# A change to a kernel

A Trainium2 kernel in raw Bass. Each change is traced through the code before it is run; then its result is given, and at the end why.

## The inputs

From the reference program:

~~~python
D_MODEL = 1024
BATCH = 1
SEQ = 256
DEPTH = 2
N_HEADS = 16
HEAD_DIM = D_MODEL // N_HEADS
ATTN_W = N_HEADS * HEAD_DIM
DIL_PAIRS = ((128, 1), (512, 4), (2048, 16))
N_DIL = len(DIL_PAIRS)
BLOCK = 128
KV_RANK = 256
N_IDX_HEADS = 8
IDX_DIM = 64
TOPK_MAX = 256
N_MEM = 256
N_CROSS_HEADS = 4
CROSS_HEAD_DIM = 64
CROSS_WIDTH = N_CROSS_HEADS * CROSS_HEAD_DIM
REL_BUCKETS = 32
REL_MAX_DIST = 2048
D_FF_DENSE = 2816
N_EXPERTS = 8
TOP_K_EXPERTS = 2
D_FF_EXPERT = 3584
RMS_EPS = 1e-6
NEG_INF = -1e30
A_IN = N_DIL * ATTN_W + 2 * ATTN_W + CROSS_WIDTH
B_IN = ATTN_W + KV_RANK + N_IDX_HEADS * IDX_DIM + IDX_DIM + N_IDX_HEADS + CROSS_WIDTH
OUT_IN = ATTN_W + CROSS_WIDTH
N_EVEN = (DEPTH + 1) // 2
N_ODD = DEPTH // 2
kernel_name = "hybrid_dilated_dsa_moe_decoder"
_drawn_inputs = setup_inputs
def setup_inputs(seed: int = 0) -> dict:
    key = jax.random.key(seed)
    ks = iter(jax.random.split(key, 32))
    nrm = lambda shape, fan_in: jax.random.normal(next(ks), shape, jnp.float32) * (fan_in ** -0.5)
    gain = lambda shape: 1.0 + 0.02 * jax.random.normal(next(ks), shape, jnp.float32)
    D = D_MODEL
    return {
        "x": jax.random.normal(next(ks), (BATCH, SEQ, D), jnp.float32),
        "mem": jax.random.normal(next(ks), (BATCH, N_MEM, D), jnp.float32),
        "rel_bias": 0.2 * jax.random.normal(next(ks), (REL_BUCKETS, N_HEADS), jnp.float32),
        "mem_norm": gain((D,)),
        "final_norm": gain((D,)),
        "mixer_norm": gain((DEPTH, D)),
        "ffn_norm": gain((DEPTH, D)),
        "w_mem_kv": nrm((DEPTH, D, 2 * CROSS_WIDTH), D),
        "w_out": nrm((DEPTH, OUT_IN, D), OUT_IN),
        "even_w_in": nrm((N_EVEN, D, A_IN), D),
        "even_w_gate": nrm((N_EVEN, D, D_FF_DENSE), D),
        "even_w_up": nrm((N_EVEN, D, D_FF_DENSE), D),
        "even_w_down": nrm((N_EVEN, D_FF_DENSE, D), D_FF_DENSE),
        "odd_w_in": nrm((N_ODD, D, B_IN), D),
        "odd_kv_norm": gain((N_ODD, KV_RANK)),
        "odd_w_uk": nrm((N_ODD, KV_RANK, N_HEADS, HEAD_DIM), KV_RANK),
        "odd_w_uv": nrm((N_ODD, KV_RANK, N_HEADS, HEAD_DIM), KV_RANK),
        "odd_w_router": nrm((N_ODD, D, N_EXPERTS), D),
        "odd_w_gate": nrm((N_ODD, N_EXPERTS, D, D_FF_EXPERT), D),
        "odd_w_up": nrm((N_ODD, N_EXPERTS, D, D_FF_EXPERT), D),
        "odd_w_down": nrm((N_ODD, N_EXPERTS, D_FF_EXPERT, D), D_FF_EXPERT),
    }
def setup_inputs(seed=0):
    import zlib
    import numpy as np
    out = dict(_drawn_inputs(seed))
    spreads = {}
    factors = {'mem_norm': 4.842, 'final_norm': 2.879, 'odd_kv_norm': 3.261}
    for name, (base, spread) in spreads.items():
        noise = np.random.default_rng([zlib.crc32(name.encode()), seed]).standard_normal(out[name].shape)
        drawn = base * np.exp(spread * noise) if base else spread * noise
        out[name] = __import__('jax').numpy.asarray(drawn.astype(out[name].dtype))
    for name, factor in factors.items():
        out[name] = (out[name] * factor).astype(out[name].dtype)
    return out
~~~

## The kernel

This version passes the check below. Parts that the changes do not touch are left out, as marked.

~~~python
import math
from contextlib import ExitStack
import numpy as np
import concourse.bass as bass
from concourse import mybir
F32 = mybir.dt.float32
F32R = mybir.dt.float32r
I32 = mybir.dt.int32
U32 = mybir.dt.uint32
ALU = mybir.AluOpType
ACT = mybir.ActivationFunctionType
P = 128
D = 1024
DC = D // P
SEQ = 256
TT = SEQ // P
HEADS, HD = 16, 64
PAIRS = HEADS // 2
XPAIRS = 2
NPAIR = PAIRS + XPAIRS
# ... lines 21 to 24 left out
NBR = 3
DIL = ((128, 1), (512, 4), (2048, 16))
BUCKETS, MAX_DIST = 32, 2048
# ... lines 28 to 46 left out
LATE = PAIRS - 1
# ... lines 48 to 54 left out
def distance_buckets(n):
    half = BUCKETS // 2
# ... lines 57 to 109 left out
        last, loaded = [None] * SLOTS, [0] * SLOTS
        def add(key, slot, loads=1):
            self.at[key] = len(self.slot)
            loaded[slot] += loads
            self.previous.append(last[slot])
            self.loads.append(loaded[slot])
            last[slot] = len(self.slot)
            self.slot.append(slot)
# ... lines 118 to 144 left out
class Pair:
    def __init__(self, l, idx, par, span=None):
        self.l, self.idx, self.par = l, idx, par
        self.span = [idx] if span is None else list(span)
        self.g = 2 * idx + par
        gs = [2 * i + par for i in self.span]
        self.cross = gs[0] >= PAIRS
        self.nbr = 1 if self.cross or l else NBR
        self.kind = "cross" if self.cross else ("even", "odd")[l]
        self.mats = 1 if self.cross else self.nbr + 2
        self.gs = gs
# ... lines 156 to 159 left out
    def before(self):
        full = (NBR + 2, 3)[self.l]
        return self.value(lambda g: full * g if g <= PAIRS else full * PAIRS + g - PAIRS)
    def bank(self, m):
        full = (NBR + 2, 3)[self.l]
        g = self.gs[0]
        return 3 + ((full * g if g <= PAIRS else full * PAIRS + g - PAIRS) + m) % 2
def pair_at(l, g):
    return Pair(l, g // 2, g % 2)
def steps(l, engine, one):
    last = PAIRS // 2 - 3
    span = range(0, last + 1)
    with engine.Fori(0, last + 1) as i:
        for par in range(2):
            now = Pair(l, i, par, span)
            nxt = Pair(l, i + (par + 1) // 2, (par + 1) % 2, [k + (par + 1) // 2 for k in span])
            aft = Pair(l, i + 1, par, [k + 1 for k in span])
            one(now, nxt, aft)
    for g in range(2 * (last + 1), NPAIR):
        one(pair_at(l, g), *(pair_at(l, h) if h < NPAIR else None for h in (g + 1, g + 2)))
def build(nc, x, mem, rel_bias, gains, final_norm, consts, w_mem_kv, w_out, even_w_in, even_w_gate,
# ... lines 181 to 205 left out
    with ExitStack() as ctx:
        def sb(name, shape, dt=F32):
            return ctx.enter_context(nc.sbuf_tensor(name, shape, dt))
        def sem(name):
            return ctx.enter_context(nc.semaphore(name))
        ps = ctx.enter_context(nc.psum_tensor("ps", [P, 8, 512], F32))
# ... lines 212 to 219 left out
        XH = sb("XH", [P, TT, D])
        h_two = sb("h_two", [P, DC, 2, SEQ], F32R)
        h_hi, h_lo = h_two[:, :, 0, :], h_two[:, :, 1, :]
        m_hi = sb("m_hi", [P, NPAIR, SEQ], F32R)
        m_lo = sb("m_lo", [P, NPAIR, SEQ], F32R)
# ... lines 225 to 232 left out
        qT = sb("qT", [P, 2, NBR, SEQ])
        kT = sb("kT", [P, 2, SEQ])
        vT = sb("vT", [P, SEQ])
        vN = sb("vN", [P, TT, P])
        kx = sb("kx", [P, 2 * XPAIRS, SEQ])
        vx = sb("vx", [P, 2 * XPAIRS, TT, P])
# ... lines 239 to 250 left out
        nar = vT[0:8, :]
        ebuf = qT[0:HEADS, :, :, :].rearrange("h r b n -> h (r b n)")[:, 0:384]
# ... lines 253 to 265 left out
        qflat = qT[:, :, :, :].rearrange("p r b n -> p (r b n)")
        fgr = qflat[:, 0:512].rearrange("p (r n) -> p r n", r=2)
        fcp = (qflat[:, 768:1024], qflat[:, 1280:1536])
        diag, spread = qflat[:, 512:512 + SEQ], qflat[:, 1024:1024 + SEQ]
        fsg = z[:, 0:512].rearrange("p (r n) -> p r n", r=2)
        fh = pr[:, 0:512].rearrange("p (r n) -> p r n", r=2)
        f_hi, f_lo = c_hi, c_lo
        esg, eh = qT[:, :, :, :].rearrange("p r b n -> p (r b n)")[:, 0:WIDE], pr[:, 0:WIDE]
        e_all = h_two[:, :, :, :].rearrange("p c s n -> p (c s n)").rearrange("p (s r k n) -> p s r k n", s=2, r=2, k=WIDE // P)
        e_hi, e_lo = e_all[:, 0, :, :, :], e_all[:, 1, :, :, :]
# ... lines 276 to 281 stand in the diff
        SGT = kiT[:, :]
        lg, sel, gate_e, oh0, oh1 = (rt[:, i:i + 16].rearrange("p (t k) -> p t k", t=2)
                                     for i in (0, 16, 32, 48, 64))
        top8 = rt[:, 80:96].rearrange("p (t k) -> p t k", t=2)
        idxf = rt[:, 96:112].rearrange("p (t k) -> p t k", t=2)
        slot1 = rt[:, 112:128].rearrange("p (t k) -> p t k", t=2)
        assert COLS <= 12
        slotc = rt[:, 128:152].rearrange("p (t k) -> p t k", t=2)
# ... lines 290 to 299 left out
        s_con, s_rel, s_idn, s_gns, s_one = map(sem, ("consts_in", "rel_in", "ident_in", "gains_in", "one_ready"))
        s_x, s_mem = ([sem(f"{n}{t}_in") for t in range(TT)] for n in ("x", "mem"))
        s_e, s_eb, s_scrw, s_bias, s_bm = map(sem, ("rel_rows", "rel_rows_sb", "rows_out", "bias_in", "bias_masked"))
        s_ss, s_ms, s_sd, s_rstd, s_xh, s_ntr, s_nhi, s_nlo = map(
            sem, ("sum_squares", "mean_square", "root", "rstd", "normalised", "norm_turned", "norm_hi", "norm_lo"))
        s_nma = sem("mean_square_part")
        s_gs, s_us, s_gc, s_uc = map(sem, ("gate_summed", "up_summed", "gate_half_copied", "up_half_copied"))
        s_xrow, s_diag, s_rb, s_rbe, s_gr = map(
            sem, ("routed_rows", "rstd_diagonal", "rstd_spread", "rstd_spread_sb", "gate_scaled"))
# ... lines 309 to 318 stand in the diff
            sem, ("latent_chain", "latent_turned", "latent_hi", "latent_lo", "idx_scores", "idx_relu", "idx_added",
                  "keys_chosen", "topk_chain"))
        s_cnt, s_nar, s_lg, s_ex2, s_rch, s_sl, s_rank, s_tab = map(
            sem, ("counts_read", "narrow_sb", "logits", "gate_exp", "route_chain", "chosen", "ranked", "passes_known"))
        s_ring = [sem(f"ring_in{s}") for s in range(RING)]
        s_S, s_gat, s_ghi, s_glo, s_sgt, s_sgte = map(
            sem, ("pick_ready", "gathered", "tokens_hi", "tokens_lo", "put_turned", "putT"))
        s_added, s_turn = map(sem, ("sums_settled", "pool_turn"))
        s_im, s_idx, s_saved, s_rows, s_put, s_xback, s_now = map(
            sem, ("index_summed", "index_ready", "rows_saved", "rows_fetched", "rows_added", "x_back", "row_now_set"))
        s_silu, s_h, s_ht, s_ehi, s_elo, s_y, s_cmb, s_xadd = map(
            sem, ("silu_done", "hidden", "hidden_turned", "hidden_hi", "hidden_lo", "y_out", "combined", "x_added"))
        s_fin, s_out, s_fgin = map(sem, ("final", "stored", "final_gain_in"))
        s_yt, s_qss, s_fma, s_fms, s_fsd, s_frs, s_fg = map(
            sem, ("last_y_half", "quarter_squares", "final_mean_part", "final_mean", "final_root", "final_rstd",
# ... lines 334 to 340 left out
        def views(pair, hh):
            n0 = SEQ if pair.cross else P
            w = n0 + SEQ
            o = 512 * hh if pair.nbr == 1 else 0
            zs = zq if pair.nbr == NBR and hh else z
            return (zs[:, o:o + pair.nbr * w].rearrange("p (b s) -> p b s", b=pair.nbr),
                    pr[:, o:o + pair.nbr * w].rearrange("p (b s) -> p b s", b=pair.nbr), n0)
        def score_columns(pair, hh, t, b0, b1):
            if pair.nbr == 1:
                n0 = SEQ if pair.cross else P
# ... lines 351 to 355 left out
            else:
                src = ps[:, pair.bank(pair.nbr), hh * SEQ:(hh + 1) * SEQ]
# ... lines 358 to 360 left out
        def one_bank(pair):
            return pair.kind == "even" or pair.gs[-1] >= LATE
        def turned(pair, hh):
            return ps[:, 5 if hh == 0 or one_bank(pair) else 7, :]
        def probs(pair, hh):
            if pair.kind == "even":
                return (pn[:, 0:CAUSAL], pr[:, 0:CAUSAL])[hh]
            return pr[:, 512 * hh:512 * hh + (512 if pair.cross else CAUSAL)]
        def probs_turned(pair, hh):
            second = selm[:, :] if pair.kind == "even" else zq[:, 0:512]
# ... lines 371 to 373 left out
        def mem_bank(l, values):
            return ps[:, ((3, 4), (2, 7))[l][values], :]
# ... lines 376 to 385 left out
        def outs(split_unit, now, place):
            if isinstance(now.g, int):
# ... lines 388 to 393 left out
        def _(sp):
            def load(i, first, units, src, n=UNIT):
                prev = [U.previous[u] for u in units]
                if prev[0] is not None:
                    sp.wait_ge(s_lo, along(i, first, [p + 1 for p in prev]))
                slot = U.slot[units[0]]
                dst = raw[slot][:, 0:n].rearrange("p (c n) -> p c n", c=src.shape[1])
                sp.dma_start(dst, src).then_inc(s_raw[slot], 16)
            def mat(pair, m):
                l, g = pair.l, pair.g
                if pair.cross:
                    col = (Q_X, O_X)[l] + (g - PAIRS) * P
# ... lines 406 to 412 left out
            def stream_loads(l):
                span = range(1, PAIRS // 2)
                load_pair(pair_at(l, 0))
                load_pair(pair_at(l, 1))
                with sp.Fori(1, PAIRS // 2) as i:
                    for par in range(2):
                        load_pair(Pair(l, i, par, span))
                for key in late_units(l):
                    if key[0] == "pair":
                        load_pair(pair_at(l, key[2]))
# ... lines 423 to 427 left out
            for t in range(TT):
                sp.dma_start(XH[:, t, :], mem_d[:, t, :]).then_inc(s_mem[t], 16)
# ... lines 430 to 452 left out
            for half in range(2):
                dst = raw[U.slot[u]].rearrange("p (c n) -> p c n", c=DC)[:, :, half * HD:(half + 1) * HD]
                sp.dma_start(dst, w_in[1][:, :, O_KI:O_KI + HD]).then_inc(s_raw[U.slot[u]], 16)
# ... lines 456 to 461 left out
            def half_load(i, e):
# ... lines 463 to 469 left out
                dst = ring[s].rearrange("p (c n) -> p c n", c=src.shape[1])
                sp.dma_start(dst, src).then_inc(s_ring[s], 16)
            def half_free(i, before):
                sp.wait_ge(s_lo, before + 2 * (i - RING) + 2)
            load(0, 0, [U.at[("router", 0)]], w_router, NARROW)
            sp.wait_ge(s_at[1]["scores_read"], 2 * PAIRS + 1)
# ... lines 476 to 483 left out
            sp.wait_ge(s_at[1]["mixed"], 2 * NPAIR + 1)
# ... lines 485 to 499 left out
            for t in range(TT):
                sp.wait_ge(s_fin, 2 * t + 2)
                sp.dma_start(out_d[:, t, :], XH[:, t, :]).then_inc(s_out, 16)
            sp.wait_ge(s_out, 16 * TT)
        @block.gpsimd
        def _(pool):
# ... lines 506 to 519 left out
            def mask_pair(g, par, first):
                if not first:
                    pool.wait_ge(s_at[0]["probs"], 2 * g - 2)
                for b in range(NBR):
                    m = con[:, C_MASK + b * 256:C_MASK + (b + 1) * 256].rearrange("p (o s) -> p o s", o=1)
                    nc.gpsimd.tensor_tensor(bmp[:, par, :, b, :], bias[:, bass.ds(2 * g, 2), :],
# ... lines 526 to 528 left out
            with pool.Fori(1, PAIRS // 2) as i:
                for par in range(2):
                    mask_pair(2 * i + par, par, False)
# ... lines 532 to 537 left out
            save(token_rows, XH, 2)
# ... lines 539 to 559 left out
        def _(pe):
            mm, tr = nc.tensor.matmul, nc.tensor.transpose
            def mm3(dst, a, b, start, stop, **kw):
                mm(dst, a[0], b[0], start=start, stop=False, **kw)
                mm(dst, a[0], b[1], start=False, stop=False, **kw)
                return mm(dst, a[1], b[0], start=False, stop=stop, **kw)
# ... lines 566 to 572 left out
            HS, MS, CS = (h_hi, h_lo), (m_hi, m_lo), (c_hi, c_lo)
            def tok(t):
                return slice(t * P, (t + 1) * P)
            def keep_warm(n, bank):
                two = h_two[:, 0, :, :].rearrange("p s n -> p (s n)")
                for _ in range(n):
                    mm(ps[:, bank, :], h_hi[:, 0, 0:P], two, start=True, stop=True)
            def norm_turn(k):
                for c in range(DC):
                    if DC * k + c >= 4:
                        pe.wait_ge(s_nlo, DC * k + c - 3)
                    if c % (DC // 2) == 0:
                        if k in PLAIN:
                            pe.wait_ge(s_xr, XR[k] - 1 + c // (DC // 2))
                        else:
                            pe.wait_ge(s_xh, XH_AT[k] + TT + TT * (c // (DC // 2)))
                    for t in range(TT):
                        last = tr(norm_bank(c)[:, tok(t)], (X if k in PLAIN else XH)[:, t, c * P:(c + 1) * P], ident)
                    last.then_inc(s_ntr, 1)
            def product(dst, w, src, kc, norm=None):
                for c in range(kc):
                    if norm is not None:
# ... lines 595 to 611 stand in the diff
                pe.wait_ge(S["evacuated"], pair.before() + pair.mats)
                for t in range(TT):
                    last = tr(value_bank(pair)[:, tok(t)], vT[:, tok(t)], ident)
                last.then_inc(S["turned_v"], 1)
            def keys(pair):
# ... lines 617 to 623 stand in the diff
                    turns = [[(0, 0), (1, 0)]] * 2
                else:
                    turns = [[(1, 2), (0, 0), (0, 1), (0, 2), (1, 0), (1, 1)], [(1, 0), (0, 0), (0, 1), (0, 2), (1, 1), (1, 2)]]
                for i in range(len(turns[0])):
                    for hh in range(2):
                        t, b = turns[hh][i]
                        r = slice(HD * hh, HD * hh + HD)
                        if (hh, b) == (1, 2) and t:
                            pe.wait_ge(S["third_left"], pair.g + 1)
                        last = mm(score_columns(pair, hh, t, b, b + 1)[:, 0, :], qT[r, pair.par, b, tok(t)],
                                  k[r, 0:SEQ if pair.cross or t else P], start=True, stop=True)
                        if (hh, b) == (0, 2) and t:
                            last.then_inc(S["third_left"], 1)
                        if i == len(turns[0]) - 1:
                            last.then_inc(S["scores"], 1)
            def turn_probs(pair, hh):
                S = s_at[pair.l]
                pe.wait_ge(S["probs"], 2 * pair.g + hh + 1)
                pe.wait_ge(S["probsT"], 2 * pair.g + 1 + (hh if one_bank(pair) else 0))
                if pair.kind == "even" and not hh:
                    pe.wait_ge(S["values"], pair.g + 1)
                for a, b in ([(0, 0), (1, 2), (2, 1), (3, 3)] if pair.cross else [(0, 0), (1, 1), (2, 2)]):
                    last = tr(turned(pair, hh)[:, tok(b)], probs(pair, hh)[:, tok(a)], ident)
                last.then_inc(S["probs_turned"], 1)
            def mix(pair):
                S = s_at[pair.l]
                pe.wait_ge(S["probsT"], 2 * pair.g + 3)
                pe.wait_ge(S["mix_lo"], pair.g + 1)
                if not pair.cross:
                    pe.wait_ge(S["values"], pair.g + 1)
                v = (vx[:, pair.l * XPAIRS + pair.gs[0] - PAIRS, :, :] if pair.cross else vN[:, :, :])
                for t in range(TT):
                    for hh in range(2):
                        h = slice(HD * hh, HD * hh + HD)
                        n0 = 0 if pair.cross else P * t
                        last = mm(ps[h, 6, n0:SEQ], v[:, t, h], probs_turned(pair, hh)[:, SEQ * t:SEQ * (t + 1) - n0],
                                  start=(t == 0), stop=(t == TT - 1))
                        if t == TT - 1:
# ... lines 662 to 668 stand in the diff
                    else:
                        pe.wait_ge(s_at[l]["values"], PAIRS)
                pe.wait_ge(s_at[l]["mix_lo"], ch + 2)
                w = split(0, 0, [U.at[("out", l, ch)]], 1)
                for t in range(TT):
                    for hf in range(2):
                        last = mm3(out_banks(t)[:, hf, :], part(MS, A_, ch, tok(t)),
                                   part(w, A_, 0, slice(hf * 512, (hf + 1) * 512)), ch == 0, ch == NPAIR - 1,
                                   skip_group_check=True)
                        if ch == NPAIR - 1 and (t, hf) != (1, 1):
                            last.then_inc(s_row0, 1)
                last.then_inc(s_used, 1)
            def step(now, nxt, aft):
                l = now.l
                def p(*ms):
                    for m in ms:
                        if m < nxt.mats:
                            project(nxt, m)
                if isinstance(now.g, int) and now.g >= LATE:
                    ahead = {LATE: ((), (0,)), LATE + 1: ((1, 2), (3,)), LATE + 2: ((4, 5), (6,))}[now.g]
                    if not now.cross:
                        project(nxt, 0)
# ... lines 691 to 696 left out
                    if nxt is not None:
                        scores(nxt)
# ... lines 699 to 701 left out
                if not now.cross:
# ... lines 703 to 707 left out
                scores(nxt)
                p(4)
                mix(now)
            def stream(l, norm=None, behind_queries=None):
                pe.sem_inc(s_at[l]["mixed"], 1)
                pe.sem_inc(s_at[l]["probs_turned"], 1)
                first = pair_at(l, 0)
                for m in range(first.mats):
                    project(first, m, norm if m == 0 else None)
                    if m == 0 and behind_queries is not None:
# ... lines 718 to 720 left out
                scores(first)
                steps(l, pe, step)
                for ch in range(LATE, NPAIR):
                    out_unit(l, ch)
            pe.wait_ge(s_one, 2)
            for _ in range(8):
                mm(ps[:, 3, 0:SEQ], zq[:, 0:P], zq[:, 0:SEQ], start=True, stop=True)
            pe.wait_ge(s_rel, 32)
            mm(ps[0:HEADS, 2, 0:384], relb[:, :], con[0:BUCKETS, C_HOT:C_HOT + 384], start=True, stop=True).then_inc(s_e, 1)
            pe.wait_ge(s_idn, 16)
            norm_turn(NORM_MEM)
            for n in range(8):
# ... lines 733 to 736 left out
                for k in range(2):
                    c = 2 * q + k
                    if l == 0:
                        pe.wait_ge(s_nlo, DC * NORM_MEM + c + 1)
                    for j in range(XPAIRS):
                        mm3(mem_bank(l, 0)[:, j * SEQ:(j + 1) * SEQ], part(w, A_, k, tok(j)), part(MS, A_, c, A_),
                            c == 0 and j == 0, c == DC - 1, skip_group_check=True)
                    for t in range(TT):
                        last = mm3(mem_bank(l, 1)[:, t * SEQ:(t + 1) * SEQ], part(MS, A_, c, tok(t)),
                                   part(w, A_, k, slice(XPAIRS * P, 2 * XPAIRS * P)),
                                   c == 0 and t == 0, c == DC - 1, skip_group_check=True)
                last.then_inc(s_used, 1)
# ... lines 749 to 753 left out
            def ffn_unit(i, first, ns, start=False, stop=False, norm=None):
                kind, c0 = FFN[ns[0]]
                c = along(i, first, [FFN[n][1] for n in ns])
                w = split(i, first, [U.at[("ffn", n)] for n in ns], 1 if kind == "down" else DC)
                par = c0 % 2
                if kind == "down":
                    pe.wait_ge(s_fa, c + 1)
                    for t in range(TT):
                        for hf in range(2):
                            last = mm3(ps[:, 2 * t + hf, :], part((f_hi, f_lo), A_, par, tok(t)),
                                       part(w, A_, 0, slice(hf * 512, (hf + 1) * 512)), start, stop, skip_group_check=True)
                            if stop and (t, hf) != (1, 1):
                                last.then_inc(s_row0, 1)
                    last.then_inc(s_used, 1)
                    return
# ... lines 769 to 782 stand in the diff
            mm(ps[:, 0, 0:SEQ], ones, diag, start=True, stop=True).then_inc(s_rb, 1)
            for n in range(2, 8):
                ffn_unit(0, 0, [n], start=FFN[n] == ("down", 0))
            span = range(1, FFN_LOOPS)
            with pe.Fori(1, FFN_LOOPS) as i:
                for k in range(6):
                    ffn_unit(i, 1, [2 + 6 * b + k for b in span])
            for n in range(2 + 6 * FFN_LOOPS, len(FFN)):
# ... lines 791 to 793 left out
            w = split(0, 0, [U.at[("idx", IDX_KEY)]], DC)
            product(ps[:, 2, 0:SEQ], w, HS, DC, NORM_MIX1)
            def narrow(u, sb_count):
                product(ps[0:8, 7, 0:SEQ], split(0, 0, [u], DC, NARROW), HS, DC, NORM_FFN1 if sb_count == 2 else None)
# ... lines 798 to 802 left out
            for j in range(4):
                w = split(0, 0, [U.at[("idx", IDX_Q + j)]], DC)
                product(ps[:, 3 + j // 2, (j % 2) * SEQ:(j % 2 + 1) * SEQ], w, HS, DC)
            turning = narrow(U.at[("idx", IDX_W)], 1)
            next(turning)
            def latent(n):
                w = split(0, 0, [U.at[("idx", IDX_C + n)]], 4)
                for t in range(TT):
                    for c in range(4):
                        last = mm3(ps[:, 5 + t, 0:RANK], part(HS, A_, 4 * n + c, tok(t)), part(w, A_, c, A_),
                                   n == 0 and c == 0, n == 1 and c == 3, skip_group_check=True)
                last.then_inc(s_used, 1)
            for h in range(IDX_HEADS):
# ... lines 816 to 821 left out
                mm(ps[:, h % 2, 0:P], qiT[r, h // 2, 0:P], kiT[r, 0:P], start=True, stop=True)
                mm(ps[:, h % 2, P:CAUSAL], qiT[r, h // 2, P:SEQ], kiT[r, :], start=True, stop=True).then_inc(s_isc, 1)
# ... lines 824 to 842 left out
            mm(ps[:, 6, 0:8], tri, sel[:, 0, :], start=True, stop=True)
            mm(ps[:, 6, 8:16], ones, sel[:, 0, :], start=True, stop=False)
            mm(ps[:, 6, 8:16], tri, sel[:, 1, :], start=False, stop=True)
            mm(ps[:, 6, 16:24], ones, sel[:, 0, :], start=True, stop=False)
            mm(ps[:, 6, 16:24], ones, sel[:, 1, :], start=False, stop=True).then_inc(s_rank, 1)
            def gather_first():
# ... lines 849 to 851 left out
                for c in range(DC):
                    for t in range(TT):
                        last = mm(ps[:, gather_bank(c), (c % 4) * P:(c % 4 + 1) * P], XH[:, t, c * P:(c + 1) * P], Sg[:, t, :],
# ... lines 855 to 857 left out
            def gather(p):
                pe.wait_ge(s_rows, 16 * p)
                for c in range(DC):
# ... lines 861 to 863 left out
            def index(p):
                pe.wait_ge(s_S, p + 1)
                for t in range(TT):
                    last = mm(ps[:, 6, 0:2], Sg[:, t, :], known[:, t, :], start=(t == 0), stop=(t == TT - 1))
                last.then_inc(s_im, 1)
            def combine_last():
# ... lines 870 to 874 left out
                for t in range(TT):
                    for hf in range(2):
                        if t == 0:
                            pe.wait_ge((s_y, s_yt)[hf], (n_pass + 1, 1)[hf])
                        mm(ps[:, (6, 0)[t] + hf, :], SGT[:, tok(t)], ysb[:, hf * 512:(hf + 1) * 512],
                           start=True, stop=True).then_inc(s_cmb, 1)
            def expert_unit(u, p):
# ... lines 882 to 905 left out
                last.then_inc(s_used, 1)
# ... lines 907 to 917 left out
            with pe.Fori(0, n_pass) as p:
                for u in range(PASS_UNITS):
                    if u in (0, DC // 2):
                        pe.wait_ge(s_glo, 2 * p + 1 + 2 * u // DC)
# ... lines 922 to 935 left out
        def _(act):
            A = nc.scalar.activation
            def hi(i, first, units, n=UNIT):
# ... lines 939 to 941 left out
                if prev[0] is not None:
                    act.wait_ge(s_used, along(i, first, [p + 1 for p in prev]))
                nc.scalar.copy(w_hi[:, slot, 0:n], raw[slot][:, 0:n]).then_inc(s_hi, 1)
            def hi_mat(pair, m):
                if pair is not None and not pair.cross and m < pair.mats:
                    hi(pair.idx, pair.span[0], pair.unit(m), width(pair, m))
            def norm_stats(k):
                src = XH if k == NORM_MEM else X
# ... lines 950 to 974 left out
            def norm_hi(k):
                act.wait_ge(s_gns, 16)
                dst = m_hi if k == NORM_MEM else h_hi
                for c in range(DC):
                    act.wait_ge(s_ntr, DC * k + c + 1)
                    A(dst[:, c, :], norm_bank(c), ACT.Copy,
                      scale=gn[:, GCOL[k] + c:GCOL[k] + c + 1]).then_inc(s_nhi, 1)
            def evac(pair, m):
                S = s_at[pair.l]
# ... lines 984 to 989 stand in the diff
                    act.wait_ge(S["mixed"], 2 * pair.g - 1)
# ... lines 991 to 997 stand in the diff
                if pair.kind == "even" and hh:
                    act.wait_ge(S["summed"], 2 * pair.g + 1)
                zv, pv, n0 = views(pair, hh)
                for t, (a, b) in enumerate(((0, n0), (n0, n0 + SEQ))):
                    last = A(pv[:, :, a:b], zv[:, :, a:b], ACT.Exp, bias=nmx[:, hh, t:t + 1], accum_out=den[:, hh, t:t + 1])
                last.then_inc(S["exp"], 1)
            def probsT(pair, hh):
                S = s_at[pair.l]
                act.wait_ge(S["probs_turned"], 2 * pair.g + hh + 2)
                act.wait_ge(S["mixed"], 2 * pair.g + 1)
                n = 512 if pair.cross else CAUSAL
                nc.scalar.copy(probs_turned(pair, hh)[:, 0:n], turned(pair, hh)[:, 0:n]).then_inc(S["probsT"], 1)
            def step(now, nxt, aft):
                S = s_at[now.l]
                def e(m):
                    if now.gs[-1] < LATE:
                        evac(nxt, m)
                    elif not now.cross and m < XPAIRS:
                        evac((nxt, aft)[m], 0)
                def values():
                    if not now.cross:
                        act.wait_ge(S["turned_v"], now.g + 1)
                        nc.scalar.copy(vN[:, :, :].rearrange("p t n -> p (t n)"), value_bank(now)).then_inc(S["values"], 1)
# ... lines 1021 to 1023 left out
                if now.kind == "even":
# ... lines 1025 to 1028 left out
                    values()
# ... lines 1030 to 1041 left out
                else:
                    exps(now, 1)
                    e(0)
                    values()
# ... lines 1046 to 1054 left out
                act.wait_ge(S["mixed"], 2 * now.g + 3)
                nc.scalar.copy(m_hi[:, bass.ds(now.g, 1), :].rearrange("p o n -> p (o n)"), ps[:, 6, 0:SEQ]).then_inc(S["mix_hi"], 1)
                outs(hi, now, 5)
            def stream(l, done):
                act.sem_inc(s_at[l]["probsT"], 1)
                a, b = pair_at(l, 0), pair_at(l, 1)
# ... lines 1061 to 1068 left out
            nc.scalar.copy(ebuf, ps[0:HEADS, 2, 0:384]).then_inc(s_eb, 1)
            hi(0, 0, [U.at[("mem", 0)]])
            norm_hi(NORM_MEM)
            def mem_out(l):
                act.wait_ge(s_used, U.at[("mem", 4 * l + 3)] + 1)
                two = slice(XPAIRS * l, XPAIRS * (l + 1))
                nc.scalar.copy(kx[:, two, :].rearrange("p j n -> p (j n)"), mem_bank(l, 0)).then_inc(s_me, 1)
                nc.scalar.copy(vx[:, two, :, :], mem_bank(l, 1).rearrange("p (t j n) -> p j t n", t=TT, j=XPAIRS)).then_inc(s_me, 1)
# ... lines 1077 to 1085 left out
            for m in range(3):
                hi_mat(pair_at(0, 0), m)
# ... lines 1088 to 1094 left out
            def half_copy(i, first, ns):
# ... lines 1096 to 1099 left out
                act.wait_ge(s_used, along(i, first, [U.at[("ffn", n)] + 1 for n in ns]))
                if c0:
                    act.wait_ge((s_gs, s_us)[k], along(i, first, [FFN[n][1] for n in ns]))
                nc.scalar.copy(fcp[k], ps[:, (4, 6)[k] + c0 % 2, SEQ:2 * SEQ]).then_inc((s_gc, s_uc)[k], 1)
# ... lines 1104 to 1135 left out
            def narrow_out(u, count):
                act.wait_ge(s_used, u + 1)
                nc.scalar.copy(nar, ps[0:8, 7, 0:SEQ]).then_inc(s_nar, 1)
            act.wait_ge(s_used, U.at[("idx", IDX_KEY)] + 1)
            nc.scalar.copy(kiT[:, :], ps[:, 2, 0:SEQ])
            for j in range(2):
                act.wait_ge(s_used, U.at[("idx", IDX_Q + 2 * j + 1)] + 1)
                nc.scalar.copy(qiT[:, 2 * j:2 * j + 2, :].rearrange("p a n -> p (a n)"), ps[:, 3 + j, :]).then_inc(s_qie, 1)
# ... lines 1144 to 1150 left out
            act.wait_ge(s_used, U.at[("idx", IDX_C + 1)] + 1)
# ... lines 1152 to 1163 left out
            def expert_hi(u, p):
# ... lines 1165 to 1167 left out
                act.wait_ge(s_used, PASS_UNITS * p + BASE + u - SLOTS + 1)
                nc.scalar.copy(w_hi[:, slot, :], ring[s][:, (u % 2) * UNIT:(u % 2 + 1) * UNIT]).then_inc(s_hi, 1)
# ... lines 1170 to 1173 left out
            for t in range(TT):
                A(XH[:, t, :], X[:, t, :], ACT.Copy, scale=rstd[:, t:t + 1]).then_inc(s_xrow, 1)
# ... lines 1176 to 1192 left out
            def y_out(p, n=D):
                act.wait_ge(s_used, PASS_UNITS * p + BASE)
# ... lines 1195 to 1198 left out
            def one_pass(p, last):
                for u in range(SLOTS, PASS_UNITS):
                    v = u - SLOTS
                    kind, j, q = ORDER[v]
                    if kind == "gate" and v == last_unit(kind, j):
                        act.wait_ge(s_used, PASS_UNITS * p + BASE + v + 1)
# ... lines 1205 to 1238 left out
            A(XH[:, 1, 0:512], X[:, 1, 0:512], ACT.Copy, scale=frs[:, 1:2]).then_inc(s_fin, 1)
        @block.vector
        def _(dve):
            V = nc.vector
            def rest(dst, src, lead):
                return V.tensor_tensor(dst, src, lead.bitcast(F32), ALU.subtract)
# ... lines 1245 to 1251 left out
            def lo_mat(pair, m):
                if pair is not None and not pair.cross and m < pair.mats:
                    lo(pair.idx, pair.span[0], pair.unit(m), width(pair, m))
            def rest_scaled(dst, src, gain, lead):
                return V.scalar_tensor_tensor(out=dst, in0=src, scalar=gain, in1=lead.bitcast(F32),
# ... lines 1257 to 1261 left out
            def norm_rows(k):
                src = XH if k == NORM_MEM else X
# ... lines 1264 to 1277 left out
                if k == NORM_MIX0:
                    dve.wait_ge(s_ntr, DC)
                for hf in range(2):
                    q = slice(hf * 512, (hf + 1) * 512)
                    for t in range(TT):
                        V.tensor_scalar(XH[:, t, q], src[:, t, q], rstd[:, t:t + 1], None, ALU.mult).then_inc(s_xh, 1)
            def norm_lo(k):
                hi_, lo_ = (m_hi, m_lo) if k == NORM_MEM else (h_hi, h_lo)
                for c in range(DC):
                    dve.wait_ge(s_nhi, DC * k + c + 1)
                    rest_scaled(lo_[:, c, :], norm_bank(c), gn[:, GCOL[k] + c:GCOL[k] + c + 1],
                                hi_[:, c, :]).then_inc(s_nlo, 1)
            def read_scores(pair, hh, t, b0, b1):
                zv, pv, n0 = views(pair, hh)
                dst = zv[:, b0:b1, (0, n0)[t]:(n0, n0 + SEQ)[t]]
                src = score_columns(pair, hh, t, b0, b1)
                if pair.cross:
                    return V.tensor_scalar(dst, src, SCALE, None, ALU.mult)
                cols = slice(P, SEQ) if t == 0 else slice(0, SEQ)
                add = bmp[:, pair.par, hh, b0:b1, cols] if pair.l == 0 else bias[:, bass.ds(2 * pair.g + hh, 1), cols]
                return V.scalar_tensor_tensor(out=dst, in0=src, scalar=SCALE, in1=add, op0=ALU.mult, op1=ALU.add)
            def head_scores(pair):
                S = s_at[pair.l]
                if pair.kind == "even":
                    dve.wait_ge(s_bm, NBR * pair.g + NBR)
                    dve.wait_ge(S["scores"], 2 * pair.g + 2)
                    read_scores(pair, 0, 1, 2, 3)
                    read_scores(pair, 1, 1, 2, 3).then_inc(S["third_read"], 1)
                for hh in range(2):
                    n = 2 * pair.g + hh
                    zv, pv, n0 = views(pair, hh)
                    dve.wait_ge(S["scores"], n + 1)
                    read_scores(pair, hh, 0, 0, pair.nbr)
                    read_scores(pair, hh, 1, 0, min(pair.nbr, 2)).then_inc(S["scores_read"], 1)
                    dve.wait_ge(S["scores_read"], n + 2)
                    if pair.kind == "odd":
                        V.tensor_tensor(zv[:, 0, :], zv[:, 0, :], selm[:, :], ALU.add).then_inc(S["masked"], 1)
                        dve.wait_ge(S["masked"], n + 1)
# ... lines 1316 to 1321 stand in the diff
                zv, pv, n0 = views(pair, hh)
                dve.wait_ge(S["exp"], n + 1)
                V.reciprocal(rden[:, hh, :], den[:, hh, :]).then_inc(S["dve_rden"], 1)
                src = pv[:, 0, :]
                if pair.nbr == NBR:
                    if hh:
                        dve.wait_ge(S["probs"], n)
# ... lines 1329 to 1334 left out
                if pair.kind == "even" and not hh:
                    dve.wait_ge(S["probs_turned"], n + 1)
                for t, (a, b) in enumerate(((0, n0), (n0, n0 + SEQ))):
                    last = V.tensor_scalar(probs(pair, hh)[:, a:b], src[:, a:b], rden[:, hh, t:t + 1], None, ALU.mult)
                last.then_inc(S["probs"], 1)
            def step(now, nxt, aft):
                S = s_at[now.l]
                if now.l == 0:
                    head_probs(now, 0)
# ... lines 1344 to 1354 stand in the diff
                    outs(lo_now, now, 0)
                    if now.cross and nxt is not None:
                        head_scores(nxt)
                    lo_mat(aft, 0)
                    outs(lo_now, now, 1)
                    lo_mat(aft, 1)
                    lo_mat(aft, 2)
                    outs(lo_now, now, 2)
                if nxt is not None and not now.cross:
                    head_scores(nxt)
                if nxt is not None and now.l == 1:
# ... lines 1366 to 1371 stand in the diff
                outs(lo_now, now, 5)
            def stream(l):
                dve.sem_inc(s_at[l]["scores_read"], 1)
                dve.sem_inc(s_at[l]["mix_lo"], 1)
                if l == 1:
                    choose_keys()
                else:
# ... lines 1379 to 1384 stand in the diff
                    head_probs(pair_at(l, 0), 0)
                steps(l, dve, step)
            def residual(n, need, banks):
                for t in range(TT):
                    for hf in range(2):
                        if (t, hf) != (1, 1):
                            dve.wait_ge(s_row0, 3 * (n - 1) + 2 * t + hf + 1)
                        else:
                            dve.wait_ge(s_used, need)
# ... lines 1394 to 1409 left out
            residual(1, U.at[("out", 0, NPAIR - 1)] + 1, out_banks)
# ... lines 1411 to 1422 left out
            def hidden(i, first, ns):
# ... lines 1424 to 1426 left out
                par = c0 % 2
                c = along(i, first, [FFN[n][1] for n in ns])
                dve.wait_ge(s_used, along(i, first, [U.at[("ffn", n)] + 1 for n in ns]))
                if kind == "gate":
# ... lines 1431 to 1433 left out
                    V.tensor_tensor(fgr[:, par, :], fcp[0], ps[:, 4 + par, 0:SEQ], ALU.add).then_inc(s_gs, 1)
                    dve.wait_ge(s_gs, c + 1)
                    V.tensor_tensor(fgr[:, par, :], fgr[:, par, :], spread, ALU.mult).then_inc(s_gr, 1)
                    return
                dve.wait_ge(s_uc, c + 1)
                V.tensor_tensor(fh[:, par, :], fcp[1], ps[:, 6 + par, 0:SEQ], ALU.add).then_inc(s_us, 1)
                dve.wait_ge(s_us, c + 1)
                dve.wait_ge(s_fs, c + 1)
                V.tensor_tensor(fh[:, par, :], fh[:, par, :], fsg[:, par, :], ALU.mult).then_inc(s_fh, 1)
                dve.wait_ge(s_fh, along(i, first, [2 * FFN[n][1] + 1 for n in ns]))
                V.tensor_tensor(fh[:, par, :], fh[:, par, :], spread, ALU.mult).then_inc(s_fh, 1)
                dve.wait_ge(s_fh, along(i, first, [2 * FFN[n][1] + 2 for n in ns]))
                V.tensor_copy(f_hi[:, par, :], fh[:, par, :]).then_inc(s_fhi, 1)
                dve.wait_ge(s_fhi, c + 1)
                rest(f_lo[:, par, :], fh[:, par, :], f_hi[:, par, :]).then_inc(s_fa, 1)
# ... lines 1449 to 1487 left out
            def meanwhile(k):
                if k == 2:
                    lo_mat(pair_at(1, 0), 0)
# ... lines 1491 to 1642 left out
            def one_pass(p, last):
                for u in range(SLOTS, PASS_UNITS):
                    v = u - SLOTS
                    kind, j, q = ORDER[v]
                    if kind == "up" and v == last_unit(kind, j):
                        dve.wait_ge(s_silu, NT * p + j + 2)
                        dve.wait_ge(s_used, PASS_UNITS * p + BASE + v + 1)
# ... lines 1650 to 1682 left out
            dve.wait_ge(s_used, PASS_UNITS * n_pass + BASE)
# ... lines 1684 to 1741 left out
~~~

## The check

Each version is built for the chip and then run in the instruction-level simulator with its race detector on. The run must end, and the outputs must be finite and agree with the reference within bounds. A version can fail by a data race, a semaphore race, a deadlock, NaN or inf, wrong values, a read of memory that it has not written, or a refusal by the build. The simulator fills memory that was never written with NaN and refuses most reads of bytes that still belong to an earlier tile.

## Change 1, to the kernel above

~~~diff
--- before.py
+++ after.py
@@ -276,6 +276,7 @@
         g_hi = m_hi[:, 0:4, :].rearrange("p c n -> p (c n)").rearrange("p (c n) -> p c n", c=DC)
         g_lo = m_lo[:, 0:4, :].rearrange("p c n -> p (c n)").rearrange("p (c n) -> p c n", c=DC)
         ysb = z[:, 0:D]
+        half = XH[:, 0, 0:512].rearrange("p (r n) -> p r n", r=2)
         fin_gain = qiT[:, :, :].rearrange("p c n -> p (c n)")
         Sg = pn[:, 0:256].rearrange("p (t s) -> p t s", t=TT)
         picked = XH[:, 0, :]
@@ -309,10 +310,11 @@
         s_xr, s_row0 = map(sem, ("residual_added", "row_quarter_complete"))
         s_raw = [sem(f"raw_in{s}") for s in range(SLOTS)]
         s_hi, s_lo, s_used = map(sem, ("unit_hi", "unit_lo", "unit_used"))
-        names = ("evacuated", "turned_v", "values", "scores", "scores_read", "masked", "max", "exp",
+        names = ("evacuated", "cross_queries", "turned_v", "values", "scores", "scores_read", "masked", "max", "exp",
                  "added", "summed", "third_left", "third_read", "probs", "probs_turned", "probsT", "mixed", "mix_hi", "mix_lo", "dve_rden")
         s_at = [{n: sem(f"{n}{l}") for n in names} for l in range(2)]
         s_me = sem("mem_evacuated")
+        s_half = sem("half_copied")
         s_fs, s_fh, s_fhi, s_fa = map(sem, ("ffn_silu", "ffn_hidden", "ffn_hidden_hi", "ffn_hidden_lo"))
         s_wi, s_qie, s_wie = map(sem, ("idx_weights_turned", "idx_qk_sb", "idx_weights_sb"))
         s_cch, s_ctr, s_chi, s_clo, s_isc, s_rl, s_acc, s_sel, s_tk = map(
@@ -595,17 +597,29 @@
                         pe.wait_ge(s_nlo, DC * norm + c + 1)
                     last = mm3(dst, part(w, A_, c, A_), part(src, A_, c, A_), c == 0, c == kc - 1)
                 last.then_inc(s_used, 1)
+            def wide_product(dst, w, norm=None):
+                for k in range(DC):
+                    if norm is not None:
+                        pe.wait_ge(s_nlo, DC * norm + k + 1)
+                    mm(dst, w[0][:, k, :], h_two[:, k, :, :].rearrange("p s n -> p (s n)"),
+                       start=k == 0, stop=k == DC - 1, skip_group_check=True)
+                    last = mm(dst[:, 0:SEQ], w[1][:, k, :], h_hi[:, k, :], start=False, stop=k == DC - 1,
+                              skip_group_check=True)
+                last.then_inc(s_used, 1)
             def project(pair, m, norm=None):
                 S = s_at[pair.l]
                 n = pair.before() + m
                 if not (isinstance(n, int) and n < 2):
-                    pe.wait_ge(S["evacuated"], n - 1)
+                    pe.wait_ge(S["evacuated"], pair_at(pair.l, PAIRS).before() if pair.cross else n - 1)
                 if pair.l == 0 and m == 0 and norm is None:
                     pe.wait_ge(S["third_read"], PAIRS if pair.cross else pair.g)
                 src, kc = (CS, RC) if pair.kind == "odd" and m > 0 else (HS, DC)
                 if src is CS:
                     pe.wait_ge(s_clo, RC)
                 w = split(pair.idx, pair.span[0], pair.unit(m), kc, width(pair, m))
+                if pair.kind == "even":
+                    wide_product(ps[:, pair.bank(m), :], w, norm)
+                    return
                 product(ps[:, pair.bank(m), 0:SEQ], w, src, kc, norm)
             def turn_values(pair):
                 S = s_at[pair.l]
@@ -617,7 +631,10 @@
                 return kx[:, pair.l * XPAIRS + pair.gs[0] - PAIRS, :] if pair.cross else kT[:, pair.par, :]
             def scores(pair):
                 S = s_at[pair.l]
-                pe.wait_ge(S["evacuated"], pair.before() + (1 if pair.cross else pair.nbr + 1))
+                if pair.cross:
+                    pe.wait_ge(S["cross_queries"], pair.g - PAIRS + 1)
+                else:
+                    pe.wait_ge(S["evacuated"], pair.before() + pair.nbr + 1)
                 pe.wait_ge(S["scores_read"], 2 * pair.g + 1)
                 k = keys(pair)
                 if pair.nbr == 1:
@@ -662,7 +679,7 @@
                             last.then_inc(S["mixed"], 1)
             def out_unit(l, ch):
                 if ch == 0:
-                    pe.wait_ge(s_at[l]["evacuated"], pair_at(l, NPAIR - 1).before() + 1)
+                    pe.wait_ge(s_at[l]["cross_queries"], XPAIRS)
                     pe.wait_ge(s_at[l]["scores_read"], 2 * PAIRS + 1)
                     if l == 0:
                         pe.wait_ge(s_at[l]["third_read"], PAIRS)
@@ -769,14 +786,7 @@
                 if c0 >= 2:
                     pe.wait_ge(s_gs if kind == "gate" else s_us, c - 1)
                 bank = (4 if kind == "gate" else 6) + par
-                for k in range(DC):
-                    if norm is not None:
-                        pe.wait_ge(s_nlo, DC * norm + k + 1)
-                    mm(ps[:, bank, :], w[0][:, k, :], h_two[:, k, :, :].rearrange("p s n -> p (s n)"),
-                       start=k == 0, stop=k == DC - 1, skip_group_check=True)
-                    last = mm(ps[:, bank, 0:SEQ], w[1][:, k, :], h_hi[:, k, :], start=False, stop=k == DC - 1,
-                              skip_group_check=True)
-                last.then_inc(s_used, 1)
+                wide_product(ps[:, bank, :], w, norm)
             ffn_unit(0, 0, [0], norm=NORM_FFN0)
             ffn_unit(0, 0, [1])
             pe.wait_ge(s_diag, 1)
@@ -984,6 +994,12 @@
                 if pair is None or m >= pair.mats:
                     return
                 act.wait_ge(s_used, along(pair.idx, pair.span[0], [u + 1 for u in pair.unit(m)]))
+                if pair.kind == "even":
+                    n = pair.before() + m
+                    if not (isinstance(n, int) and n < 2):
+                        act.wait_ge(S["evacuated"], n - 1)
+                    nc.scalar.copy(half[:, (3 + pair.bank(m)) % 2, :], ps[:, pair.bank(m), SEQ:2 * SEQ]).then_inc(s_half, 1)
+                    return
                 if pair.gs[0] == NPAIR - 1:
                     act.wait_ge(S["scores"], 2 * (pair.g - 2) + 2)
                 elif not (isinstance(pair.g, int) and pair.g < 2):
@@ -991,7 +1007,7 @@
                 if not pair.cross and m == pair.nbr + 1 and not (isinstance(pair.g, int) and pair.g < 1):
                     act.wait_ge(S["turned_v"], pair.g)
                 dst = qT[:, pair.par, m, :] if m < pair.nbr else kT[:, pair.par, :] if m == pair.nbr else vT[:, :]
-                nc.scalar.copy(dst, ps[:, pair.bank(m), 0:SEQ]).then_inc(S["evacuated"], 1)
+                nc.scalar.copy(dst, ps[:, pair.bank(m), 0:SEQ]).then_inc(S["cross_queries" if pair.cross else "evacuated"], 1)
             def exps(pair, hh):
                 S = s_at[pair.l]
                 act.wait_ge(S["max"], 2 * pair.g + hh + 1)
@@ -1316,6 +1332,16 @@
                     for t, (a, b) in enumerate(((0, n0), (n0, n0 + SEQ))):
                         last = V.tensor_reduce(nmx[:, hh, t:t + 1], zv[:, :, a:b], mybir.AxisListType.XY, ALU.max, negate=True)
                     last.then_inc(S["max"], 1)
+            def halves(pair, m):
+                S = s_at[0]
+                dve.wait_ge(s_half, pair.before() + m + 1)
+                if not (isinstance(pair.g, int) and pair.g < 2):
+                    dve.wait_ge(S["mixed"], 2 * pair.g - 1)
+                if m == pair.nbr + 1 and not (isinstance(pair.g, int) and pair.g < 1):
+                    dve.wait_ge(S["turned_v"], pair.g)
+                dst = qT[:, pair.par, m, :] if m < pair.nbr else kT[:, pair.par, :] if m == pair.nbr else vT[:, :]
+                V.tensor_tensor(dst, half[:, (3 + pair.bank(m)) % 2, :], ps[:, pair.bank(m), 0:SEQ],
+                                ALU.add).then_inc(S["evacuated"], 1)
             def head_probs(pair, hh):
                 S = s_at[pair.l]
                 n = 2 * pair.g + hh
@@ -1344,11 +1370,18 @@
                 def low(m):
                     lo_mat(aft, m)
                     outs(lo_now, now, m)
+                def add(m):
+                    if now.gs[-1] < LATE:
+                        halves(nxt, m)
                 if now.kind == "even":
+                    add(0)
                     low(0)
+                    add(1)
                     low(1)
                     head_probs(now, 1)
+                    add(2)
                     low(2)
+                    add(3)
                     low(3)
                 else:
                     head_probs(now, 1)
@@ -1366,6 +1399,7 @@
                     head_probs(nxt, 0)
                 if now.kind == "even":
                     low(4)
+                    add(4)
                 dve.wait_ge(S["mix_hi"], now.g + 1)
                 rest(m_lo[:, bass.ds(now.g, 1), :].rearrange("p o n -> p (o n)"), ps[:, 6, 0:SEQ],
                      m_hi[:, bass.ds(now.g, 1), :].rearrange("p o n -> p (o n)")).then_inc(S["mix_lo"], 1)
@@ -1379,6 +1413,8 @@
                     for m in range(pair_at(l, 0).mats):
                         lo_mat(pair_at(l, 0), m)
                 for m in range(pair_at(l, 1).mats):
+                    if l == 0:
+                        halves(pair_at(l, 0), m)
                     lo_mat(pair_at(l, 1), m)
                 head_scores(pair_at(l, 0))
                 if l == 1:
~~~

### Trace

1. The hunks in order.
 - `half` is a view of `XH[:, 0, 0:512]`, two slots of 256 fp32.
 - A `cross_queries` semaphore is added per layer, and one `s_half`.
 - `wide_product` is lifted out of `ffn_unit`. `project` uses it for even pairs, writing all 512 columns of bank 3 or 4, and its cross wait changes.
 - `scores` and `out_unit` wait on `cross_queries` for cross pairs.
 - `ffn_unit` calls `wide_product`.
 - `evac` for an even pair copies columns 256:512 into `half`, and cross pairs increment `cross_queries`.
 - `halves` on VectorE adds the two halves into `qT`, `kT` or `vT` and increments `evacuated`.
 - `add(m)` calls are placed in VectorE's `step`, and `halves(pair_at(0,0), m)` in its `stream`.

2. Arithmetic. The old `mm3` gives hi·hi + w_hi·h_lo + w_lo·h_hi. `wide_product` streams `h_two[:, k]`, which is [hi | lo], past `w[0]`: columns 0:256 hold w_hi·h_hi and 256:512 hold w_hi·h_lo. The second `mm` adds w_lo·h_hi into `dst[:, 0:SEQ]`. Left plus right is the same three terms. At k=0 only the first `mm` has `start`, covering all 512 columns, and the second accumulates onto bits just set. The Trainium skill's PSUM page says the first matmul of a group clears the bank's bits and the later ones add. That holds here, and 512 fp32 is exactly one bank.

3. Operands. `half` is fp32 SBUF, and ScalarE reads PSUM and writes it. `halves` has one SBUF and one PSUM input, within the PSUM page's limit of one PSUM tensor input for a VectorE instruction. `dst` is fp32 SBUF. The matmul operands have the form that `ffn_unit` already used. No new space is allocated.

4. Slots. `bank(m)` is 3 + (5g+m)%2, so `(3 + bank) % 2` is (5g+m)%2 = n%2. In the loops g advances by 2, n by 10, and parity stays. ScalarE's write of unit n waits `S["evacuated"]` ≥ n-1, so unit n-2, the last user of that slot, has been added. VectorE waits `s_half` ≥ n+1. At n=0 and 1 there is no wait and no earlier user. At n=2 the wait is 1; at n=39 it is 38. Both directions are closed.

5. Could the PE overwrite a bank while VectorE or ScalarE still reads it? `project` for n waits `evacuated` ≥ n-1, posted by VectorE's add of n-2, which itself waited for ScalarE's copy of n-2. Within one bank the copy and the add are serial. Copy n+1 may run beside add n, but in the other bank. No collision there.

6. The third-branch scores of the second query tile (t = 1) sit in `bank(pair.nbr)`, the bank of unit 5g+3, in both halves. `scores` waits `before + nbr + 1` = 5g+4, so unit 5g+3 has been read by both engines. Unit 5g+4 is in the other bank. Unit 5(g+1) has the same parity as 5g+3, and its `project` waits `third_read` ≥ g+1. The newly used upper columns are covered by this same wait.

7. Is `XH` idle? It held `mem`, then the normalised x; the PE's `norm_turn` reads it. The first copy into `half` waits `s_used` for unit 0, whose last matmul waits for the last `s_nlo` of NORM_MIX0, which follows the transposes of all eight chunks. Thus all reads of `XH` end before the first write. The mem pass was turned earlier (`dve.wait_ge(s_ntr, DC)`). A printed later writer, `A(XH[:, t, :], ...)` with `s_xrow`, belongs to layer 1, after 40 additions whose count the PE has waited for. The left-out norm code shows no use inside the stream. Closed on the printed lines.

8. `qT` now gets VectorE writes. For g ≥ 2, `halves` waits `mixed` ≥ 2g-1. `mixed` starts at 1, so this means mix(g-2) is done, and the scores of g-2 before it. `vT` waits `turned_v` ≥ g, meaning pair g-1 was turned. These are the waits ScalarE had. `ebuf` also lies in `qT`, read by a DMA; whatever ScalarE waited on before its former `qT` write still precedes its copies if it stands before `evac`, and `s_half` carries it to VectorE. That wait is in left-out lines.

9. Cross pairs. `pair_at(l, PAIRS).before()` is 40 for layer 0 and 24 for layer 1, exactly the counts without cross increments. Pair 8 uses bank 3 and pair 9 bank 4, in either layer (40%2 = 24%2 = 0). `scores` waits 1 and 2 on `cross_queries`; `out_unit` waits 2. `evac` for pair 8 waits `mixed` ≥ 15, so mix(6) is done. For pair 9 it waits `scores` ≥ 16, so the scores of 7 are done. Both release the parity of `qT`, and VectorE's earlier write there precedes those scores. Each semaphore has one incrementing engine per layer: `evacuated0` VectorE, `evacuated1` ScalarE.

10. Deadlock in `step`. VectorE's `add(0)` and `add(1)` precede `head_probs(now, 1)`, so ScalarE's `e(0)` and `e(1)` must not stand behind work needing `probs` of hh=1. ScalarE's order for even pairs is partly left out. VectorE already ran `low(0)` and `low(1)` before `head_probs(now, 1)`, so ScalarE's first splits of `aft` already come before it. Each `add(m)` stands just before `low(m)` for m to 3. `add(3)` precedes `head_scores(nxt)`, whose scores need four additions. `add(4)` follows it, and the PE's `p(4)` follows `scores(nxt)`. ScalarE's `e(2)` needs `add(0)`, `e(3)` needs `add(1)`, `e(4)` needs `add(2)`. `head_probs(now, 1)` before `add(2)` needs `exps(now, 1)`, which needs only `max` and `summed` already posted. No printed cycle.

11. Coverage. `add` works while `now.gs[-1] < LATE`, so steps 0 to 6 add pairs 1 to 7; `e(m)` has the same guard. `stream` adds pair 0. Total 40, as needed. For nxt=1 in the loop's first trip, `mixed` ≥ 1 is met by `pe.sem_inc`.

12. Start of `stream`. VectorE does five `lo_mat` for pair 0, then `halves(0, m)` and `lo_mat(1, m)` alternately. ScalarE's `evac` of unit 2 waits the first addition. If ScalarE split unit 3 or 4 of pair 0 only after that `evac`, VectorE would stall in `lo_mat`. Three are split before `stream`; the placement of the others is in left-out lines, so this remains the one open dependency.

13. Weighing. Data, banks, counts and arithmetic all close. The riskiest new access is the write of `half` in `XH`, closed by `act.wait_ge(S["evacuated"], n - 1)` and, for the first units, by the `s_used` wait. The residual risk is a deadlock through ScalarE's unseen order or an unseen wait on the old cross count. The forecast is a pass.

Verdict before the run: it passes the check (chance of passing: 77 in 100).

### Result

The version passed the check. It also gave the right result on a Trainium2 chip.

## Why change 1 passed

A near version failed with a data race:

~~~text
RaceCondition: Single-core race (core 0)
READ(vT) without proper synchronization with prior op WRITE(vT) which is DVE instruction #279, but this READ is only synchronized with DVE instructions through #273.
Prior Instruction I-8255 : DVE TensorTensor wait:S[turned_v0]>=7 out=[dt.float32@vT_set:[[256, 128], [1, 256]]] in=[dt.float32@XH_set+256:[[2048, 128], [1, 256]], dt.float32@ps_set+2048:[[4096, 128], [1, 256]]] op=AluOpType.add  update:S[evacuated0]++1
[cut]
~~~

From that version to this one:

~~~diff
--- before.py
+++ after.py
@@ -311,5 +311,5 @@
         s_raw = [sem(f"raw_in{s}") for s in range(SLOTS)]
         s_hi, s_lo, s_used = map(sem, ("unit_hi", "unit_lo", "unit_used"))
-        names = ("evacuated", "turned_v", "values", "scores", "scores_read", "masked", "max", "exp",
+        names = ("evacuated", "cross_queries", "turned_v", "values", "scores", "scores_read", "masked", "max", "exp",
                  "added", "summed", "third_left", "third_read", "probs", "probs_turned", "probsT", "mixed", "mix_hi", "mix_lo", "dve_rden")
         s_at = [{n: sem(f"{n}{l}") for n in names} for l in range(2)]
@@ -611,5 +611,5 @@
                 n = pair.before() + m
                 if not (isinstance(n, int) and n < 2):
-                    pe.wait_ge(S["evacuated"], n - 1)
+                    pe.wait_ge(S["evacuated"], pair_at(pair.l, PAIRS).before() if pair.cross else n - 1)
                 if pair.l == 0 and m == 0 and norm is None:
                     pe.wait_ge(S["third_read"], PAIRS if pair.cross else pair.g)
@@ -632,5 +632,8 @@
             def scores(pair):
                 S = s_at[pair.l]
-                pe.wait_ge(S["evacuated"], pair.before() + (1 if pair.cross else pair.nbr + 1))
+                if pair.cross:
+                    pe.wait_ge(S["cross_queries"], pair.g - PAIRS + 1)
+                else:
+                    pe.wait_ge(S["evacuated"], pair.before() + pair.nbr + 1)
                 pe.wait_ge(S["scores_read"], 2 * pair.g + 1)
                 k = keys(pair)
@@ -677,5 +680,5 @@
             def out_unit(l, ch):
                 if ch == 0:
-                    pe.wait_ge(s_at[l]["evacuated"], pair_at(l, NPAIR - 1).before() + 1)
+                    pe.wait_ge(s_at[l]["cross_queries"], XPAIRS)
                     pe.wait_ge(s_at[l]["scores_read"], 2 * PAIRS + 1)
                     if l == 0:
@@ -1005,5 +1008,5 @@
                     act.wait_ge(S["turned_v"], pair.g)
                 dst = qT[:, pair.par, m, :] if m < pair.nbr else kT[:, pair.par, :] if m == pair.nbr else vT[:, :]
-                nc.scalar.copy(dst, ps[:, pair.bank(m), 0:SEQ]).then_inc(S["evacuated"], 1)
+                nc.scalar.copy(dst, ps[:, pair.bank(m), 0:SEQ]).then_inc(S["cross_queries" if pair.cross else "evacuated"], 1)
             def exps(pair, hh):
                 S = s_at[pair.l]
~~~

The place that could break is the count that `turn_values` trusts: `pe.wait_ge(S["evacuated"], pair.before() + pair.mats)`. For pair 7 it asks for 40 before transposing `vT`. In the kernel before the change ScalarE posted every `evacuated` increment in queue order, cross pairs after all 40 even units, so 40 meant that `vT` was written.

The change gives the layer-0 even increments to VectorE's `halves`, while ScalarE still copies the cross queries. What keeps the count honest is `.then_inc(S["cross_queries" if pair.cross else "evacuated"], 1)`: `evacuated0` then has VectorE's 40 additions only, and the cross waits in `scores` and `out_unit` move to the new name.

The near version left ScalarE's cross copies on `evacuated`. Its message names the unordered write: `wait:S[turned_v0]>=7`, output `vT`, inputs at `XH_set+256` and `ps_set+2048`, which is pair 7, m = 4, unit 39, slot 1, bank 4. Its `project` for pair 8 waited `n - 1` = 39, so the cross copy could come before the addition of unit 39, and thirty-nine additions plus one cross copy also make 40. The repair raises that wait to 40 as well. The message gives only `READ(vT)`; the only read of `vT` in the printed lines is the transpose in `turn_values`. The rule comes from the code and the message: a count shows which write is done only if no other engine's increment can stand in for it. The near version on a chip: not run.

The trace in hindsight. The forecast was right. Step 9 decided it: "Each semaphore has one incrementing engine per layer", with cross waits of 1 and 2 and the count 40 recounted correctly. It did not follow that to `turn_values`, whose wait for 40 is what a stray cross increment would satisfy, and step 13 named `half` in `XH` as the riskiest access instead.

Steps 7, 8, 10 and 12 rested partly on left-out lines: the norm code, the `ebuf` wait, ScalarE's order in `step`, and where units 3 and 4 of pair 0 are split. The pass settles the deadlock doubts of steps 10 and 12 for the simulated run, and the separate chip result was right.

To carry over. When some increments of a counted semaphore move to a second engine, check every wait on that count for a total that the other engine's increments could reach early, and where they could, give the remaining producer its own semaphore or make its increments wait for those that the count stands for.
